# A change to a kernel

A Trainium2 kernel in Tile. Each change is traced through the code before it is run; then its result is given, and at the end why.

## The inputs

From the reference program:

~~~python
D_MODEL = 1024
BATCH = 1
SEQ = 512
DEPTH = 1
D_MIX = D_MODEL
D_A = D_MIX // 2
D_B = D_MIX - D_A
N_HEADS_A = 8
HEAD_DIM_A = D_A // N_HEADS_A
N_GROUPS_B = 8
GROUP_DIM_B = D_B // N_GROUPS_B
CHUNK = 128
CONV_WIDTH = 31
D_IN = 2 * D_A + 2 * D_B
D_FF = -(-8 * D_MODEL // (3 * 256)) * 256
N_MOD = 6
EPS = 1e-6
DEPTH_2 = 2
HEAD_DIM = 64
FOX_HEADS = 8
NSA_HEADS = 8
NSA_KV_GROUPS = 2
NSA_GROUP_SIZE = NSA_HEADS // NSA_KV_GROUPS
CMP_BLOCK = 32
CMP_STRIDE = 16
SLC_BLOCK = 64
N_SELECT = 16
WINDOW = 512
Q_BLOCK = 128
POOL_WINDOWS = (2, 4, 8, 16)
POOL_GROUP = D_MODEL // len(POOL_WINDOWS)
FFN_HIDDEN = -(-8 * D_MODEL // (3 * 256)) * 256
RMS_EPS = 1e-6
NEG_INF = -1e30
BIG = 1e30
N_EVEN = (DEPTH_2 + 1) // 2
N_ODD = DEPTH_2 // 2
MIX_WIDTH = (FOX_HEADS + NSA_HEADS) * HEAD_DIM
KV_DIM = NSA_KV_GROUPS * HEAD_DIM
IN_COLS = sum(IN_SIZES)
_drawn_inputs = setup_inputs
def setup_inputs(seed=0):
    out = dict(first_inputs(seed))
    for name, value in second_inputs(seed + 1).items():
        if name != "x":
            out[name + "_2"] = value
    return out
def setup_inputs(seed=0):
    import zlib
    import numpy as np
    out = dict(_drawn_inputs(seed))
    spreads = {}
    factors = {'b_in': 4.644, 'a_ln_g': 4.483, 'a_ln_b': 8.0, 'b_conv_b': 4.27, 'b_gn_b': 6.684}
    for name, (base, spread) in spreads.items():
        noise = np.random.default_rng([zlib.crc32(name.encode()), seed]).standard_normal(out[name].shape)
        drawn = base * np.exp(spread * noise) if base else spread * noise
        out[name] = __import__('jax').numpy.asarray(drawn.astype(out[name].dtype))
    for name, factor in factors.items():
        out[name] = (out[name] * factor).astype(out[name].dtype)
    return out
~~~

## The kernel

This version passes the check below. Parts that the changes do not touch are left out, as marked.

~~~python
from collections import deque
from contextlib import ExitStack, nullcontext
from functools import partial
import concourse.bass as bass
import concourse.tile as tile
from concourse import mybir
from concourse._compat import with_exitstack
F32 = mybir.dt.float32
F32R = mybir.dt.float32r
AF = mybir.ActivationFunctionType
OP = mybir.AluOpType
AX = mybir.AxisListType
PSUM = bass.MemoryType.PSUM
P = 128
S = 512
D = 1024
KD = 8
FF = 2816
KF = 22
KF0 = 14
HS = 256
EPS = 1e-6
HALVES = ((0, 256), (256, 512))
FULL = ((0, 512),)
NB = 41
class Ordered:
    def __init__(self, tc, eng):
        self.tc, self.eng, self.on = tc, eng, False
    def __getattr__(self, name):
        f = getattr(self.eng, name)
        def g(*a, **k):
            ins = f(*a, **k)
            if self.on:
                self.tc.keep_in_program_order(ins)
            return ins
        return g
@with_exitstack
def body(ctx: ExitStack, tc: tile.TileContext, I: dict, out, dbg=None):
    nc = tc.nc
    cp = ctx.enter_context(tc.tile_pool(name="cp", bufs=1))
    ar = ctx.enter_context(tc.tile_pool(name="ar", bufs=NB))
    tp = ctx.enter_context(tc.tile_pool(name="tp", bufs=1))
    ps = ctx.enter_context(tc.tile_pool(name="ps", bufs=1, space=PSUM))
    V, G, SC, TE = (Ordered(tc, e) for e in (nc.vector, nc.gpsimd, nc.scalar, nc.tensor))
    def ordered(on):
        V.on = SC.on = TE.on = on
    def A(name, dt=F32):
        return ar.tile([P, 2, S], dt, tag="m", name=name)
    def T(name="t"):
        return tp.tile([P, S], F32, tag="t", name=name, bufs=4)
    def SQ():
        return tp.tile([P, S], F32, tag="sq", name="sq", bufs=3)
    def ACC():
        return tp.tile([P, S], F32, tag="acc", name="acc", bufs=3)
    def small(w, name):
        return tp.tile([P, w], F32, tag=f"sm{w}", name=name, bufs=6)
    def MM():
        return ps.tile([P, S], F32, tag="mm", name="mm", bufs=4)
    def ST():
        return ps.tile([P, S], F32, tag="st", name="st", bufs=2)
    def AXP():
        return ps.tile([P, S], F32, tag="ax", name="ax", bufs=2)
    def act(o, i, f=AF.Identity, **kw):
        return SC.activation(o, i, f, **kw)
    def stt(o, a, s, b, op0, op1):
        return V.scalar_tensor_tensor(o, a, s, b, op0=op0, op1=op1)
    def tt(o, a, b, op):
        return V.tensor_tensor(o, a, b, op=op)
    def ts(o, a, s, op, s2=None, op2=None):
        if op2 is None:
            return V.tensor_scalar(o, a, s, None, op0=op)
        return V.tensor_scalar(o, a, s, s2, op0=op, op1=op2)
    def dump(name, tiles):
        if dbg is not None and name in dbg:
            for k, t in enumerate(tiles):
                nc.sync.dma_start(dbg[name][:, k, :], t)
    ident = cp.tile([P, P], F32, name="ident")
    ones = cp.tile([P, P], F32, name="ones")
    epsc = cp.tile([P, 1], F32, name="epsc")
    V.memset(ones, 1.0)
    V.memset(epsc, EPS)
    G.affine_select(ident, ones, pattern=[[-1, P]], compare_op=OP.is_equal, fill=0.0, base=0, channel_multiplier=1)
    vecs = {}
    def flat(apx):
        n = len(apx.shape)
        letters = "abcde"[:n]
        return apx.rearrange(f"{' '.join(letters)} -> ({' '.join(letters)})") if n > 1 else apx
    def load_vecs(gi, grp):
# ... lines 89 to 93 left out
        def turn():
            pt = ST()
            TE.transpose(pt[:, :r0], rt[:r0, :P], ident[:r0, :r0])
            col = cp.tile([P, r0], F32, name=f"col{gi}")
            V.tensor_copy(col, pt[:, :r0])
            c0 = 0
            for name, src, n in grp:
                vecs[name] = col[:, c0:c0 + n]
                c0 += n
        return turn
# ... lines 104 to 112 left out
    def ada_load(w, c0):
        sl = []
        for ch in range(2):
            for b in range(2):
                a = A("adaw").rearrange("p a c -> p (a c)").rearrange("p (k m) -> p k m", k=4)
                cs = slice(c0 + ch * HS, c0 + (ch + 1) * HS)
                nc.sync.dma_start(a, w[b * S:(b + 1) * S, cs].rearrange("(k p) m -> p k m", p=P))
                sl.append(a)
        return sl
    cact = cp.tile([P, KD], F32, name="cact")
    c32 = cp.tile([P, KD, 32], F32, name="c32")
    mod = cp.tile([P, 64], F32, name="mod")
    def ada_pair(sl, col, bias, bank=MM):
        pq = bank()
        for ch in range(2):
            for b in range(2):
                for j in range(4):
                    yield TE.matmul(pq[32 * j:32 * j + 32, ch * HS:(ch + 1) * HS], lhsT=c32[:, 4 * b + j, :], rhs=sl[2 * ch + b][:, j, :],
                                    start=(b == 0), stop=(b == 1))
        sb = T("adasb")
        act(sb, pq, AF.Copy)
        pt = ST()
        for j in range(4):
            yield TE.transpose(pt[:, j * P:(j + 1) * P], sb[:, j * P:(j + 1) * P], ident)
        rd = small(4, "rd")
        V.tensor_reduce(rd, pt.rearrange("p (j q r) -> p j q r", j=4, q=4)[:, :, :, 0], axis=AX.X, op=OP.add)
        tt(mod[:, col:col + 4], rd, bias, OP.add)
    X = cp.tile([P, KD, S], F32, name="X")
    class Weights:
        def __init__(self, look):
            self.look = look
            self.specs, self.loaded, self.ready, self.done = [], [], [], 0
            self.pool = False
        def plan(self, parts, kt, ncols):
            self.specs.append((parts, kt, ncols, self.pool))
        def load(self):
            parts, kt, ncols, pool = self.specs[self.done]
            n = kt * ncols
            def fl(t):
                return t.rearrange("p a c -> p (a c)")[:, :n]
            def v(t):
                return fl(t).rearrange("p (k m) -> p k m", k=kt)
# ... lines 155 to 159 left out
            def split():
                wh = A("wh", F32R)
                wl = A("wl", F32R)
                act(fl(wh), fl(raw), AF.Copy)
                (G if pool else V).tensor_tensor(fl(wl), fl(raw), fl(wh).bitcast(F32), op=OP.subtract)
                self.ready.append((v(wh), v(wl), kt))
            self.loaded.append(split)
        def _emit(self):
            if not self.loaded:
                self.load()
            self.loaded.pop(0)()
        def ahead(self, n):
            while (self.done < len(self.specs) or self.loaded) and len(self.ready) < n:
                self._emit()
        def take(self):
            r = self.take_()
            self.ahead(self.look)
            return r
        def take_(self):
            self.ahead(1)
            return self.ready.pop(0)
    W = Weights(3)
    W.pool = True
    def rows_of(w, k0, kt, c0, n):
        return w[k0 * P:(k0 + kt) * P, c0:c0 + n].rearrange("(k p) m -> p k m", p=P)
    def plan_cols(w, k0, kt, c0, n):
        W.plan([(0, P, 0, n, rows_of(w, k0, kt, c0, n))], kt, n)
# ... lines 187 to 195 left out
    for k0 in (0, 4):
        for g in range(4):
            plan_cols(I["w_out"][0], k0, 4, g * HS, HS)
    W.pool = False
    def plan_ffn(gate, up, down, pool=False):
        def gu(m):
            plan_cols(gate, 0, 8, m * P, P)
            plan_cols(up, 0, 8, m * P, P)
        def dn(m, k0, kts):
            for kt in kts:
                plan_cols(down, k0, kt, m * P, P)
                k0 += kt
# ... lines 208 to 215 left out
        for m in range(KD):
            dn(m, KF0, (8,))
    plan_ffn(I["w_ffn_in"][0][:, :FF], I["w_ffn_in"][0][:, FF:], I["w_ffn_out"][0], True)
    awi = I["attn_w_in_2"][0]
    FQ, FK, FV, FFG, NQ, KC, VC, KS, VS, KW, VW, NG = 0, 512, 1024, 1536, 1544, 2056, 2184, 2312, 2440, 2568, 2696, 2824
# ... lines 221 to 246 left out
    def wk(slabs):
        for wh, wl, kt in slabs:
            for k in range(kt):
                yield wh[:, k], wl[:, k]
    def drain(it):
        deque(it, maxlen=0)
    class Opd:
        def __init__(self, n, name, lazy=False):
            self.t = [None if lazy else A(name, F32R) for _ in range(n)]
        def mm3s(self, o, k, wh, wl, c0, c1, start, stop):
            hh, hl = self.t[k][:, 0, c0:c1], self.t[k][:, 1, c0:c1]
            yield TE.matmul(o, lhsT=wh, rhs=hh, start=start, stop=False)
            yield TE.matmul(o, lhsT=wh, rhs=hl, start=False, stop=False)
            yield TE.matmul(o, lhsT=wl, rhs=hh, start=False, stop=stop)
        def mm3(self, *a):
            drain(self.mm3s(*a))
        def put(self, k, t, c0, c1, shift=None, scale=None, eng=V):
            hh, hl = self.t[k][:, 0, c0:c1], self.t[k][:, 1, c0:c1]
            if scale is not None:
                act(hh, t, AF.Copy, scale=scale)
                stt(hl, t, scale, hh.bitcast(F32), OP.mult, OP.subtract)
            elif shift is not None:
                act(hh, t, AF.Identity, bias=shift)
                stt(hl, t, shift, hh.bitcast(F32), OP.add, OP.subtract)
            else:
                act(hh, t, AF.Copy)
                eng.tensor_tensor(hl, t, hh.bitcast(F32), op=OP.subtract)
        def tok(self, k, i):
            return self.t[k][:, 0, i * P:(i + 1) * P], self.t[k][:, 1, i * P:(i + 1) * P]
    def mm_tile(o, op, slabs, c0, c1, k0=0):
        lst = list(wk(slabs))
        for k, (wh, wl) in enumerate(lst):
            op.mm3(o, k0 + k, wh, wl, c0, c1, k == 0, k == len(lst) - 1)
    def mm_tok(o, op, slabs, i):
        lst = list(wk(slabs))
        for k, (wh, wl) in enumerate(lst):
            th, tl = op.tok(k, i)
            TE.matmul(o, lhsT=th, rhs=wh, start=(k == 0), stop=False)
            TE.matmul(o, lhsT=tl, rhs=wh, start=False, stop=False)
            TE.matmul(o, lhsT=th, rhs=wl, start=False, stop=(k == len(lst) - 1))
    def rstd(acc, c0, c1, d):
        nt = (c1 - c0) // P
        pst = ST()
        for i in range(nt):
            TE.matmul(pst[:, i:i + 1], lhsT=acc[:, c0 + i * P:c0 + (i + 1) * P], rhs=ones[:, 0:1], start=True, stop=True)
        sd = small(4, "sd")
        act(sd[:, :nt], pst[:, :nt], AF.Sqrt, scale=1.0 / d, bias=epsc)
        rs = small(4, "rs")
        V.reciprocal(rs[:, :nt], sd[:, :nt])
        return rs
    def spread(rs, n):
        psb = ST()
        for i in range(n // P):
            TE.matmul(psb[:, i * P:(i + 1) * P], lhsT=rs[:, i:i + 1].to_broadcast([P, P]), rhs=ident, start=True, stop=True)
        return psb[:, :n]
    def stats(acc, c0, c1, d):
        return spread(rstd(acc, c0, c1, d), c1 - c0)
    def acc_sq(acc, first, src, c0, c1, **kw):
        if first:
            act(acc[:, c0:c1], src, AF.Square, **kw)
        else:
            q = SQ()
            act(q[:, c0:c1], src, AF.Square, **kw)
            tt(acc[:, c0:c1], acc[:, c0:c1], q[:, c0:c1], OP.add)
    def normed(hx, acc, c0, c1, g, shift):
        psb = stats(acc, c0, c1, D)
        for k in range(KD):
            t = T()
            stt(t[:, :c1 - c0], X[:, k, c0:c1], g[:, k:k + 1], psb, OP.mult, OP.mult)
            hx.put(k, t[:, :c1 - c0], c0, c1, None if shift is None else shift[:, k:k + 1])
    adaw = [None] * 4
    W.load()
    W.load()
    for p in (0, 2):
        adaw[p] = ada_load(ada, S * p)
    W.load()
    W.load()
    for p in (1, 3):
        adaw[p] = ada_load(ada, S * p)
    turn_2 = load_vecs(2, [("cw", I["b_conv_w"], 124)])
    turn_3 = load_vecs(3, [("norm2", I["norm2_g"], 8), ("normf", I["norm_f_g"], 8), ("conv_b", I["b_conv_b"], 4), ("gn_g", I["b_gn_g"], 4),
                           ("gn_b", I["b_gn_b"], 4), ("ona", I["out_norm_a_g"], 4), ("onb", I["out_norm_b_g"], 4), ("lng", I["a_ln_g"], 4),
                           ("lnb", I["a_ln_b"], 4), ("psc", I["pool_scale_2"], 8), ("adafb", I["ada_f_b"], 16), ("pe", I["nsa_cmp_pe_2"], 32)])
    ordered(True)
    turn_c()
    act(cact, vecs["c"], AF.Silu)
    V.tensor_copy(c32, cact.unsqueeze(2).to_broadcast([P, KD, 32]))
    acc = ACC()
    pend = None
    for k in range(KD):
        pt = AXP()
        for i in range(4):
            TE.transpose(pt[:, i * P:(i + 1) * P], xt[i][:, k // 4, (k % 4) * P:(k % 4 + 1) * P], ident)
        V.tensor_copy(X[:, k, :], pt)
        if pend is not None:
            tt(acc, acc, pend, OP.add)
        if k == 0:
            act(acc, X[:, k, :], AF.Square)
        else:
            pend = SQ()
            act(pend, X[:, k, :], AF.Square)
    tt(acc, acc, pend, OP.add)
    W.ahead(2)
    turn_1()
    adab = vecs["adab"]
    p0, p2 = ada_pair(adaw[0], 0, adab[:, 0:4], AXP), ada_pair(adaw[2], 8, adab[:, 8:12], AXP)
    for _ in range(16):
        next(p0)
    rs = rstd(acc, 0, S, D)
    for _ in range(8):
        next(p2)
    rsx = ACC()
    act(rsx, spread(rs, S), AF.Copy)
    for _ in range(8):
        next(p2)
    drain(p0)
    drain(p2)
    g1 = cp.tile([P, KD], F32, name="g1")
    hx = Opd(KD, "h")
    def front(q):
        ks = slice(4 * q, 4 * q + 4)
        stt(g1[:, ks], mod[:, 8 + 4 * q:12 + 4 * q], 1.0, vecs["norm1"][:, ks], OP.add, OP.mult)
        ts_ = {}
        for k in range(4 * q, 4 * q + 5):
            if k < 4 * q + 4:
                t = ts_[k] = T()
                stt(t, X[:, k], g1[:, k:k + 1], rsx, OP.mult, OP.mult)
                act(hx.t[k][:, 0], t, AF.Identity, bias=mod[:, k:k + 1])
            if k > 4 * q:
                stt(hx.t[k - 1][:, 1], ts_[k - 1], mod[:, k - 1:k], hx.t[k - 1][:, 0].bitcast(F32), OP.add, OP.subtract)
    front(0)
    bg = deque()
    def pump(n):
        for _ in range(min(n, len(bg))):
            bg.popleft()()
    adaq = deque([(ada, S * p, 4 * p, ("adab", 4 * p)) for p in (4, 5, 6, 7, 8, 9, 10, 11)] +
                 [(I["ada_f_w"], S * p, 48 + 4 * p, ("adafb", 4 * p)) for p in range(4)])
    adal = deque()
    def ada_next(load):
        if load and adaq:
            w, c0, col, b = adaq.popleft()
            adal.append((ada_load(w, c0), col, b))
        elif not load and adal:
            sl, col, (bn, b0) = adal.popleft()
            drain(ada_pair(sl, col, vecs[bn][:, b0:b0 + 4]))
    blk = cp.tile([P, P], F32, name="blk")
    G.memset(blk, 0.0)
    for e in range(2):
        G.memset(blk[64 * e:64 * e + 64, 64 * e:64 * e + 64], 1.0 / 64)
    accB = ACC()
    cv = [A("cv"), A("cv")]
    yb = [cv[c // 2][:, c % 2] for c in range(4)]
    gl = [A("glu"), A("glu")]
    glu = [gl[c // 2][:, c % 2] for c in range(4)]
    last_tap = []
    def conv(cs, c0, c1):
        a = {}
        n = c1 - c0
        nt = n // P
        per = S // n
        banks = {}
        def first(c):
            b, o = divmod(cs.index(c), per)
            if o == 0:
                banks[b] = AXP()
            a[c] = banks[b][:, o * n:(o + 1) * n]
            with tc.issue_after(last_tap[-1]) if last_tap else nullcontext():
                ts(a[c], glu[c][:, c0:c1], cw[:, 30, c:c + 1], OP.mult, vecs["conv_b"][:, c:c + 1], OP.add)
        def tap(c, lag):
            b = max(c0, lag)
            ins = stt(a[c][:, b - c0:], glu[c][:, b - lag:c1 - lag], cw[:, 30 - lag, c:c + 1], a[c][:, b - c0:], OP.mult, OP.add)
            if lag == 30:
                last_tap.append(ins.ins)
        v = cv[cs[0] // 2][:, :, c0:c1]
        def wide(t):
            return t.rearrange("p (x t) -> p x t", x=per)
        zs = [(x0, v[:, x0:x0 + per], []) for x0 in range(0, len(cs), per)]
        def center():
            for x0, vx, z in zs:
                V.tensor_copy(vx, wide(banks[x0 // per]))
                pm = ST()
                for x in range(per):
                    TE.matmul(pm[:, x * n:(x + 1) * n], lhsT=blk, rhs=vx[:, x], start=True, stop=True)
                z.append(T("z"))
                tt(wide(z[0]), vx, wide(pm), OP.subtract)
        def scaled():
            pst = ST()
            for x0, vx, z in zs:
                q = SQ()
                act(q, z[0], AF.Square)
                for j in range(4):
                    TE.matmul(pst[:, 2 * (4 * x0 // per + j):2 * (4 * x0 // per + j) + 2], lhsT=q[:, j * P:(j + 1) * P],
                              rhs=blk.rearrange("p (e x) -> p e x", e=2)[:, :, 0], start=True, stop=True)
            m = 8 * len(zs)
            sd, rs = small(16, "sd16"), small(16, "rs16")
            act(sd[:, :m], pst[:, :m], AF.Sqrt, bias=epsc)
            V.reciprocal(rs[:, :m], sd[:, :m])
            for x0, vx, z in zs:
                pb = ST()
                for j in range(4):
                    for e in range(2):
                        r = 2 * (4 * x0 // per + j) + e
                        TE.matmul(pb[64 * e:64 * e + 64, j * P:(j + 1) * P], lhsT=rs[:, r:r + 1].to_broadcast([P, 64]), rhs=ident,
                                  start=True, stop=True)
                tt(z[0], z[0], pb, OP.mult)
        def closing():
            for x0, vx, z in zs:
                for x in range(per):
                    c = cs[x0 + x]
                    act(vx[:, x], wide(z[0])[:, x], AF.Silu, scale=vecs["gn_g"][:, c:c + 1], bias=vecs["gn_b"][:, c:c + 1])
                if per == 1:
                    acc_sq(accB, x0 == 0, vx[:, 0], c0, c1)
                else:
                    q = SQ()
                    act(wide(q), vx, AF.Square)
                    for x in range(per):
                        tt(accB[:, c0:c1], accB[:, c0:c1], wide(q)[:, x], OP.add)
        return ([partial(first, c) for c in cs] + [partial(tap, c, lag) for lag in range(1, 31) for c in cs] +
                [center, scaled, closing])
    def glu_out(c, pv, pg):
        sg = T("sg")
        act(sg, pg, AF.Sigmoid, bias=bin_[:, 12 + c:13 + c])
        stt(glu[c], pv, bin_[:, 8 + c:9 + c], sg, OP.add, OP.mult)
    def wave1():
        for h in ((0, 1), (2, 3)):
            for k in range(4):
                for x in h:
                    wh, wl, _ = sl[x]
                    yield from hx.mm3s(wave[x], k, wh[:, k], wl[:, k], 0, S, k == 0, False)
    def first_wave():
        w = wave1()
        for p in (1, 3):
            pair = ada_pair(adaw[p], 4 * p, adab[:, 4 * p:4 * p + 4], AXP)
            for n in range(16):
                yield next(pair)
                if n % 4 == 3:
                    for _ in range(4):
                        yield next(w)
            yield from pair
        yield from w
    def second_wave():
        for x in range(4):
            wh, wl, _ = sl[x]
            for k in range(4, 8):
                yield from hx.mm3s(wave[x], k, wh[:, k], wl[:, k], 0, S, False, k == 7)
    W.ahead(4)
    sl = [W.take_() for _ in range(4)]
    wave = [MM() for _ in range(4)]
    drain(first_wave())
    front(1)
    drain(second_wave())
    ordered(False)
    W.ahead(3)
    bin_ = vecs["b_in"]
    turn_2()
    turn_3()
    cw = vecs["cw"].rearrange("p (t c) -> p t c", c=4)
    for c in range(2):
        glu_out(c, wave[2 * c], wave[2 * c + 1])
    bg.extend(conv((0, 1), 0, S))
    bvs = A("bvs")
    bvb, bs = bvs[:, 0], bvs[:, 1]
    nc.sync.dma_start(bvb, I["b_in"][0:1, 512:1024].to_broadcast([P, S]))
    bs = bs.rearrange("p (h t) -> p h t", h=4)
    for e in range(2):
        nc.sync.dma_start(bs[64 * e:64 * e + 64], I["a_spatial_b"][0].rearrange("(h e) t -> e h t", e=2)[e:e + 1].to_broadcast([64, 4, P]))
    wsr = A("wsr")
    wsT = A("wsT")
    nc.sync.dma_start(wsr.rearrange("p a (h s) -> p (a h) s", h=4), I["a_spatial_w"][0].rearrange("h t s -> t h s"))
    G.affine_select(wsr, wsr, pattern=[[0, 8], [-1, P]], compare_op=OP.is_ge, fill=0.0, base=0, channel_multiplier=1)
    turn_4 = load_vecs(4, [("ng2", I["norm_g_2"], 64)])
    pump(6)
    for c in (2, 3):
        sv, sg_ = [W.take()], [W.take()]
        pv, pg = MM(), MM()
        mm_tile(pv, hx, sv, 0, S)
        pump(5)
        mm_tile(pg, hx, sg_, 0, S)
        glu_out(c, pv, pg)
        pump(9)
        ada_next(True)
    for c0, c1 in HALVES:
        bg.extend(conv((2, 3), c0, c1))
    vv = [A("vt"), A("vt")]
    vt = [vv[i // 2][:, i % 2] for i in range(4)]
    vsum = cp.tile([P, 4, 2], F32, name="vsum")
    for g in range(2):
        sl = [W.take(), W.take()]
        for i in range(4):
            pv = MM()
            mm_tok(pv[:, :HS], hx, sl, i)
            t = T("vb")
            tt(t[:, :HS], pv[:, :HS], bvb[:, g * HS:(g + 1) * HS], OP.add)
            act(vt[i][:, g * HS:(g + 1) * HS], t[:, :HS], AF.Gelu, accum_out=vsum[:, i, g:g + 1])
            pump(3)
        ada_next(False)
    for b in range(2):
        pt = ST()
        for h in range(4):
            TE.transpose(pt[:, h * P:(h + 1) * P], wsr[:, b, h * P:(h + 1) * P], ident)
        act(wsT[:, b], pt, AF.Copy)
    turn_4()
    pr = ST()
    for h in range(8):
        hp, e = divmod(h, 2)
        TE.matmul(pr[64 * e:64 * e + 64, hp * P:(hp + 1) * P], lhsT=ones[:, :64], rhs=wsT[:, h // 4, (h % 4) * P:(h % 4 + 1) * P], start=True, stop=True)
    for hp in range(4):
        stt(bs[:, hp], pr[:, hp * P:(hp + 1) * P], vecs["lnb"][:, hp:hp + 1], bs[:, hp], OP.mult, OP.add)
    nmu = cp.tile([P, 4], F32, name="nmu")
    V.tensor_reduce(nmu, vsum, axis=AX.X, op=OP.add)
    ts(nmu, nmu, -1.0 / 512, OP.mult)
    vss = cp.tile([P, 4], F32, name="vss")
    for i in range(4):
        q = SQ()
        act(q, vt[i], AF.Square, bias=nmu[:, i:i + 1], accum_out=vss[:, i:i + 1])
    act(vss, vss, AF.Sqrt, scale=1.0 / 512, bias=epsc)
    vrs = cp.tile([P, 4], F32, name="vrs")
    V.reciprocal(vrs, vss)
    tt(nmu, nmu, vrs, OP.mult)
    uu = [A("uT"), A("uT")]
    uT = [uu[c // 2][:, c % 2] for c in range(4)]
    for c in range(4):
        sl = [W.take()]
        pu = MM()
        mm_tile(pu, hx, sl, 0, S)
        act(uT[c], pu, AF.Gelu, bias=bin_[:, c:c + 1])
        act(vt[c], vt[c], AF.Identity, scale=vrs[:, c:c + 1], bias=nmu[:, c:c + 1])
        pump(7)
        if c > 1:
            ada_next(True)
    accA = ACC()
    for hp in range(4):
        pm = MM()
        for c in range(4):
            for e in range(2):
                h = 2 * hp + e
                TE.matmul(pm[64 * e:64 * e + 64, c * P:(c + 1) * P], lhsT=vt[c][:, h * 64:h * 64 + 64],
                          rhs=wsT[:, h // 4, (h % 4) * P:(h % 4 + 1) * P], start=True, stop=True)
        t = T("sp")
        stt(t.rearrange("p (c t) -> p c t", c=4), pm.rearrange("p (c t) -> p c t", c=4), vecs["lng"][:, hp:hp + 1],
            bs[:, hp].unsqueeze(1).to_broadcast([P, 4, P]), OP.mult, OP.add)
        tt(uT[hp], uT[hp], t, OP.mult)
        acc_sq(accA, hp == 0, uT[hp], 0, S)
        ada_next(False)
        if hp < 2:
            ada_next(True)
        pump(10)
    pump(max(0, len(bg) - 67))
    dump("ya", uT)
    g2 = cp.tile([P, KD], F32, name="g2")
    stt(g2, mod[:, 32:40], 1.0, vecs["norm2"], OP.add, OP.mult)
    gf = cp.tile([P, KD], F32, name="gf")
    hy = Opd(KD, "hy")
    def hy_put(k0, acc_, src, g, c0, c1, eng):
        psb = stats(acc_, c0, c1, 512)
        for k in range(4):
            t = T()
            n = c1 - c0
            stt(t[:, :n], src[k][:, c0:c1], g[:, k:k + 1], psb, OP.mult, OP.mult)
            hy.put(k0 + k, t[:, :n], c0, c1, eng=eng)
    def halved(ms):
        return [(m, c0, c1) for c0, c1 in HALVES for m in ms]
    def run(seq, n_of, step, close, before_b=None):
        left = {h: n_of for h in HALVES}
        for m, c0, c1 in seq:
            step(m, c0, c1)
            for h in HALVES:
                if c0 <= h[0] and h[1] <= c1:
                    left[h] -= 1
                    if left[h] == 0:
                        if h == HALVES[1]:
                            W.ahead(6)
                        close(*h)
    def lazy(per):
        cache = {}
        def get(m):
            if m not in cache:
                cache[m] = [W.take() for _ in range(per)]
            return cache[m]
        return get
    def gate_up_step(op, hid, get):
        def f(m, c0, c1):
            n = c1 - c0
            sl = get(m)
            if hid.t[m] is None:
                hid.t[m] = A("hid", F32R)
            pg, pu = MM(), MM()
            mm_tile(pg[:, :n], op, sl[:1], c0, c1)
            mm_tile(pu[:, :n], op, sl[1:], c0, c1)
            t = T("silu")
            act(t[:, :n], pg[:, :n], AF.Silu)
            p = T("prod")
            tt(p[:, :n], t[:, :n], pu[:, :n], OP.mult)
            hid.put(m, p[:, :n], c0, c1)
        return f
    def ffn(op, dn0, dn1, close, mid=None, each=None):
        hid = Opd(KF, "hid", lazy=True)
        get = lazy(2)
        gu = gate_up_step(op, hid, get)
# ... lines 646 to 651 left out
        def down0(m):
            o = MM()
            mm_tile(o, hid, [W.take(), W.take()], 0, S)
            dn0(m, o)
# ... lines 656 to 663 left out
        def down1(m, c0, c1):
            o = MM()
            mm_tile(o[:, :c1 - c0], hid, get2(m), c0, c1, KF0)
            dn1(m, o[:, :c1 - c0], c0, c1)
        run([(m, 0, S) for m in range(3)] + halved(range(3, KD)), KD, down1, close)
    def plain_ffn(op, gate, nxt, each):
        accx = ACC()
        def dn0(m, o):
            stt(X[:, m], o, gate[:, m:m + 1], X[:, m], OP.mult, OP.add)
        def dn1(m, o, c0, c1):
            stt(X[:, m, c0:c1], o, gate[:, m:m + 1], X[:, m, c0:c1], OP.mult, OP.add)
            acc_sq(accx, m == 0, X[:, m, c0:c1], c0, c1)
        ffn(op, dn0, dn1, lambda c0, c1: nxt(accx, c0, c1), each=each)
    class Post:
        def __init__(self, g, nxt, last=False):
            self.mg = [A("mg") for _ in range(4)]
            self.g, self.nxt = g, nxt
            self.accm = ACC()
            self.accx = None if last else ACC()
        def m(self, k, c0, c1):
            return self.mg[k // 2][:, k % 2, c0:c1]
        def close(self, c0, c1):
            psb = stats(self.accm, c0, c1, D)
            for k in range(0, KD, 2):
                t = T()
                for kk in range(k, k + 2):
                    stt(t[:, (kk - k) * HS:(kk - k + 1) * HS], self.m(kk, c0, c1), self.g[:, kk:kk + 1], psb, OP.mult, OP.mult)
                tt(X[:, k:k + 2, c0:c1], X[:, k:k + 2, c0:c1], t.rearrange("p (k t) -> p k t", k=2), OP.add)
                if self.accx is not None:
                    for kk in range(k, k + 2):
                        acc_sq(self.accx, kk == 0, X[:, kk, c0:c1], c0, c1)
            self.nxt(self.accx, c0, c1)
    def post_ffn(op, g, nxt, last=False, mid=None):
        st = {}
        def dn0(m, o):
            if "p" not in st:
                st["p"] = Post(g, nxt, last)
            act(st["p"].m(m, 0, S), o, AF.Copy)
        def dn1(m, o, c0, c1):
            p = st["p"]
            mv = p.m(m, c0, c1)
            tt(mv, mv, o, OP.add)
            acc_sq(p.accm, m == 0, mv, c0, c1)
        ffn(op, dn0, dn1, lambda c0, c1: st["p"].close(c0, c1), mid)
    def post_proj(mm, g, scale, nxt, one=False):
        p = Post(g, nxt)
        def step(m, c0, c1):
            o = MM()
            ov = o[:, :c1 - c0]
            mm(ov, m, c0, c1)
            if scale is None:
                act(p.m(m, c0, c1), ov, AF.Copy)
            else:
                act(p.m(m, c0, c1), ov, AF.Copy, scale=scale[:, m:m + 1])
            acc_sq(p.accm, m == 0, p.m(m, c0, c1), c0, c1)
        run(halved(range(KD)) if one else halved(range(4)) + halved(range(4, KD)), KD, step, p.close)
    nx = {}
    def to_norm(g, shift=None):
        nx["h"] = None
        def f(accx, c0, c1):
            if c0 == 0:
                nx["h"] = Opd(KD, "h")
            normed(nx["h"], accx, c0, c1, g, shift)
        return f
    accx = ACC()
    n2 = to_norm(g2, mod[:, 24:32])
    slabs = {}
    for c0, c1 in HALVES:
        hy_put(0, accA, uT, vecs["ona"], c0, c1, G)
        banks = [MM() for _ in range(4)]
        for k0 in (0, 4):
            if k0:
                pump(max(0, len(bg) - 65) if c0 == 0 else len(bg))
                hy_put(4, accB, yb, vecs["onb"], c0, c1, V)
            for g in range(4):
                if (k0, g) not in slabs:
                    slabs[k0, g] = W.take()
                wh, wl, _ = slabs[k0, g]
                for e in range(2):
                    m = 2 * g + e
                    ov = banks[g][:, e * HS:(e + 1) * HS]
                    cs = slice(e * P, (e + 1) * P)
                    for k in range(4):
                        for n, ins in enumerate(hy.mm3s(ov, k0 + k, wh[:, k, cs], wl[:, k, cs], c0, c1, k0 + k + e == 0, k0 + k + e == 8)):
                            if k0 + k + n == 0:
                                tc.keep_in_program_order(ins)
                    pump(4)
                for m in (2 * g, 2 * g + 1) if k0 else ():
                    stt(X[:, m, c0:c1], banks[g][:, (m % 2) * HS:(m % 2 + 1) * HS], mod[:, 16 + m:17 + m], X[:, m, c0:c1], OP.mult, OP.add)
                    acc_sq(accx, m == 0, X[:, m, c0:c1], c0, c1)
        n2(accx, c0, c1)
    dump("yb", yb)
    dump("x1", [X[:, k] for k in range(KD)])
    ng2 = vecs["ng2"].rearrange("p (l i k) -> p l i k", l=2, i=4)
    def to_block2(accx, c0, c1):
        psb = stats(accx, c0, c1, D)
        if c0 == 0:
            nx["h"], nx["acc"] = Opd(KD, "h"), ACC()
            stt(gf, mod[:, 56:64], 1.0, vecs["normf"], OP.add, OP.mult)
        for k in range(KD):
            t = T()
            n = c1 - c0
            stt(t[:, :n], X[:, k, c0:c1], gf[:, k:k + 1], psb, OP.mult, OP.mult)
            act(X[:, k, c0:c1], t[:, :n], AF.Identity, bias=mod[:, 48 + k:49 + k])
            acc_sq(nx["acc"], k == 0, X[:, k, c0:c1], c0, c1)
        normed(nx["h"], nx["acc"], c0, c1, ng2[:, 0, 0], None)
    def ada_rest(m):
        if m < 9:
            ada_next(True)
        if 3 < m < 10:
            ada_next(False)
    plain_ffn(nx["h"], mod[:, 40:48], to_block2, ada_rest)
    dump("xf", [X[:, k] for k in range(KD)])
    hu = nx["h"]
    kvt = A("kvt")
    ks, kw = kvt[:, 0], kvt[:, 1]
    t2 = A("t2")
    get4 = lazy(1)
    def evac_kv(m, o, c0, c1):
        if m >= 2:
            V.tensor_copy(kvt[:, m - 2, c0:c1], o)
            return
        rv = t2[:, m].rearrange("p (g t) -> p g t", g=2)
        ov = o.rearrange("p (t r) -> p r t", r=2)
        for g in range(2):
            for q in range(2):
                V.tensor_copy(rv[64 * q:64 * q + 64, g, c0 // 2:c1 // 2], ov[64 * g:64 * g + 64, q, :])
    for m, c0, c1 in halved(range(4)):
        o = MM()
        mm_tile(o[:, :HS], hu, get4(m), c0, c1)
        evac_kv(m, o[:, :HS], c0, c1)
    vsw = A("vsw")
    ffz = cp.tile([P, 4, 8], F32, name="ffz")
    gat = cp.tile([P, 4, 24], F32, name="gat")
    sl = [W.take() for _ in range(3)]
    for i in range(4):
        o = MM()
        mm_tok(o[:, :288], hu, sl, i)
        V.tensor_copy(vsw[:, i // 2, (i % 2) * HS:(i % 2 + 1) * HS], o[:, :HS])
        V.tensor_copy(ffz[:, i, :], o[:, 256:264])
        act(gat[:, i, :], o[:, 264:288], AF.Sigmoid)
    def pair_proj(dst, scale=None):
        o = MM()
        mm_tile(o, hu, [W.take()], 0, S)
        if scale is None:
            V.tensor_copy(dst, o)
        else:
            act(dst, o, AF.Copy, scale=scale)
# ... lines 812 to 815 left out
    bfb = cp.tile([P, 8], F32, name="bfb")
    nc.scalar.dma_start(bfb, I["fox_b_f_2"].to_broadcast([P, 8]))
    lf = cp.tile([P, 4, 8], F32, name="lf")
    e1 = cp.tile([P, 4, 8], F32, name="e1")
    e2 = cp.tile([P, 4, 8], F32, name="e2")
    e3 = cp.tile([P, 4, 8], F32, name="e3")
    tt(ffz, ffz, bfb.unsqueeze(1).to_broadcast([P, 4, 8]), OP.add)
    ts(e1, ffz, 0.0, OP.min)
    ts(e2, ffz, 0.0, OP.max)
    tt(e2, e1, e2, OP.subtract)
    act(e2, e2, AF.Exp)
    ts(e3, e2, 1.0, OP.add)
    act(lf, e3, AF.Ln)
    tt(lf, e1, lf, OP.subtract)
    stt(e1, e3, 1.0, e2, OP.subtract, OP.subtract)
    V.reciprocal(e3, e3)
    tt(e1, e1, e3, OP.mult)
    tt(lf, lf, e1, OP.add)
    misc = A("misc")
    ut, crow = misc[:, 0], misc[:8, 1]
    G.memset(ut, 1.0)
    G.affine_select(ut[:, :P], ut[:, :P], pattern=[[1, P]], compare_op=OP.is_ge, fill=0.0, base=0, channel_multiplier=-1)
    pc = AXP()
    for j in range(4):
        TE.matmul(pc[:8, j * P:], lhsT=lf[:, j, :], rhs=ut[:, :S - j * P], start=(j == 0), stop=(j == 3))
    V.tensor_copy(crow, pc[:8, :])
    pt = AXP()
    for i in range(4):
        TE.transpose(pt[:, 8 * i:8 * i + 8], crow[:, i * P:(i + 1) * P], ident[:8, :8])
    nct = cp.tile([P, 4, 8], F32, name="nct")
# ... lines 846 to 849 left out
    dist, vcp = dv[:, 0], dv[:, 1]
    G.iota(dist, pattern=[[-1, S]], base=384, channel_multiplier=1, allow_small_or_imprecise_dtypes=True)
    G.affine_select(dist, dist, pattern=[[-1, S]], compare_op=OP.is_ge, fill=1e33, base=384, channel_multiplier=1)
    pe = vecs["pe"].rearrange("p (b j) -> p b j", b=2)
    kcT = cp.tile([P, 32], F32, name="kcT")
    V.memset(kcT, 0.0)
    V.memset(vcp, 0.0)
    w2 = cp.tile([64, 2, 64], F32, name="w2")
    nc.scalar.dma_start(w2, I["nsa_cmp_w2_2"][0].rearrange("b e d -> e b d"))
    for b in range(2):
# ... lines 860 to 863 left out
        for q in range(2):
            for g in range(2):
                tt(xx[:, 8 * q:8 * q + 8, 31 * g:31 * g + 31], t2v[:, :, g, q:q + 31],
                   pe[:, b, 8 * q:8 * q + 8].unsqueeze(2).to_broadcast([P, 8, 31]), OP.add)
        ph = AXP()
        for j in range(16):
            TE.matmul(ph[:64, :62], lhsT=w1[:, j, :], rhs=xx[:, j, :], start=(j == 0), stop=(j == 15))
        gz = T("gz")
        act(gz[:64, :62], ph[:64, :62], AF.Gelu_apprx_tanh)
        pk = AXP()
        if b == 0:
            for g in range(2):
                TE.matmul(pk[64 * g:64 * g + 64, :31], lhsT=w2[:, 0, :], rhs=gz[:64, 31 * g:31 * g + 31], start=True, stop=True)
            V.tensor_copy(kcT[:, :31], pk[:, :31])
        else:
            for r in range(4):
                for g in range(2):
                    TE.matmul(pk[32 * r:32 * r + 31, 64 * g:64 * g + 64], lhsT=gz[:64, 31 * g:31 * g + 31], rhs=w2[:, 1, :],
                              start=True, stop=True, tile_position=(0, 32 * r))
                V.tensor_copy(vcp.rearrange("p (g r d) -> p g r d", g=2, r=4)[32 * r:32 * r + 31, :, r, :],
                              pk[32 * r:32 * r + 31, :P].rearrange("p (g d) -> p g d", g=2))
    slope = [2.0 ** -(h + 1) for h in range(8)]
    dcm = cp.tile([P, 4, 32], F32, name="dcm")
    G.iota(dcm, pattern=[[P, 4], [-16, 32]], base=-31, channel_multiplier=1, allow_small_or_imprecise_dtypes=True)
    G.affine_select(dcm, dcm, pattern=[[P, 4], [-16, 32]], compare_op=OP.is_ge, fill=1e33, base=-31, channel_multiplier=1)
    ptc = A("ptc")
    def compressed(i):
        o = [AXP(), AXP()]
        for h in range(8):
            g, r = divmod(h, 4)
            TE.matmul(o[g][:, 32 * r:32 * r + 32], lhsT=nq[r][64 * g:64 * g + 64, i * P:(i + 1) * P], rhs=kcT[64 * g:64 * g + 64, :],
                      start=True, stop=True)
        lg = T("lg")
        for h in range(8):
            stt(lg[:, 32 * h:32 * h + 32], dcm[:, i], slope[h], o[h // 4][:, 32 * (h % 4):32 * (h % 4) + 32], OP.mult, OP.add)
        lv = lg[:, :HS].rearrange("p (h n) -> p h n", h=8)
        mn = small(8, "mnc")
# ... lines 901 to 904 left out
        sm = small(8, "smc")
        V.tensor_reduce(sm, lv, axis=AX.X, op=OP.add)
        ts(sm, sm, 1e-30, OP.max)
        V.reciprocal(sm, sm)
        tt(sm, sm, gat[:, i, :].rearrange("p (h b) -> p h b", b=3)[:, :, 0], OP.mult)
        tt(lv, lv, sm.unsqueeze(2).to_broadcast([P, 8, 32]), OP.mult)
        tq = AXP()
        for g in range(2):
            TE.transpose(tq[:, g * P:(g + 1) * P], lg[:, g * P:(g + 1) * P], ident)
# ... lines 914 to 916 left out
    BLK = ((1, 384), (2, 0), (1, 0), (0, 0))
    def parts(big_, sm_):
        f = big_.rearrange("p a c -> p (a c)")
        return [f[:, 0:512], f[:, 512:1024], sm_]
    def scores(u):
        q, k, r0, bias, gate = u
        bw = parts(A("pw"), SQ())
        sc = [MM(), MM(), MM()]
        for i in (3, 2, 0, 1):
            b, off = BLK[i]
            w = P * (i + 1)
            TE.matmul(sc[b][:, off:off + w], lhsT=q[r0:r0 + 64, i * P:(i + 1) * P], rhs=k[r0:r0 + 64, :w], start=True, stop=True)
        bt = bias(bw)
        mn, sm = small(4, "mn"), small(4, "sm")
        pv = [None] * 4
        for i in (3, 2, 0, 1):
            b, off = BLK[i]
            w = P * (i + 1)
            p = bw[b][:, off:off + w]
            V.tensor_tensor_reduce(out=p, in0=sc[b][:, off:off + w], in1=bt[i], scale=1.0, scalar=1e30, op0=OP.add, op1=OP.min,
                                   accum_out=mn[:, i:i + 1])
            act(p, p, AF.Exp, bias=mn[:, i:i + 1], scale=-1.0, accum_out=sm[:, i:i + 1])
            pv[i] = p
        ts(sm, sm, 1e-30, OP.max)
        V.reciprocal(sm, sm)
        if gate is not None:
# ... lines 943 to 946 left out
    def transposed(pv):
        tw = parts(A("pt"), ACC())
        spots = [[(0, i, i * P) for i in range(4)], [(1, i, (i - 1) * P) for i in range(1, 4)] + [(3, 3, 384)], [(2, 2, 0), (2, 3, P)]]
        for b in range(3):
            o = AXP()
            for j, i, off in spots[b]:
                TE.transpose(o[:, off:off + P], pv[i][:, j * P:(j + 1) * P], ident)
# ... lines 954 to 959 left out
    def fox_bias(h):
        def f(bw):
            cb = AXP()
            TE.matmul(cb, lhsT=oneh[:, h, :], rhs=crow, start=True, stop=True)
            bt = [None] * 4
            for i in (3, 2, 0, 1):
# ... lines 966 to 983 left out
    for g in range(2):
        for i in range(4):
            def fv_step(g=g, i=i):
                if g not in fvs:
                    fvs[g] = [W.take(), W.take()]
                o = MM()
                mm_tok(o[:, :HS], hu, fvs[g], i)
                act(fv[i][:, g * HS:(g + 1) * HS], o[:, :HS], AF.Copy)
# ... lines 992 to 994 left out
    for p in range(4):
        st = {}
        def nsa_bias(e, p=p, st=st):
            def f(bw):
                if "t" not in st:
                    st["t"] = A("alibi")
                    for ee in range(2):
                        G.tensor_scalar(st["t"][:, ee], dist, slope[p + 4 * ee], None, op0=OP.mult)
                return [st["t"][:, e, 384 - P * i:S] for i in range(4)]
            return f
        br = []
        for bi, kk in enumerate((ks, kw)):
# ... lines 1007 to 1011 left out
            br.append(us)
        groups.append((p, True, p, br))
    for p in range(4):
        us = []
        for e in range(2):
            h = 2 * p + e
            us.append(((fq[p], fk[p], 64 * e, fox_bias(h), None), (lambda j, h=h: fv[j][:, h * 64:h * 64 + 64])))
        groups.append((4 + p, False, p, [us]))
    ot = Opd(KD, "ot", lazy=True)
    units_ = []
    for gi, (k, cmpb, p, br) in enumerate(groups):
# ... lines 1023 to 1026 left out
    def pv_pair(n):
        gi, bi, e, u, vf = units_[n]
        k, cmpb, p, br = groups[gi]
        first = bi == 0
        last = bi == len(br) - 1
        if first:
            acc_o[gi] = ST()
            if cmpb:
                for ee in range(2):
                    TE.matmul(acc_o[gi][64 * ee:64 * ee + 64, :], lhsT=vcp[:, (4 * ee + p) * 64:(4 * ee + p + 1) * 64], rhs=ptc[:, ee],
                              start=True, stop=False)
        o = acc_o[gi]
        for j in range(4):
# ... lines 1040 to 1042 left out
        if last:
            ot.t[k] = A("ot", F32R)
            ot.put(k, o, 0, S)
    nu = len(units_)
    for s in range(nu + 2):
        if s < nu:
# ... lines 1049 to 1058 left out
    geta = lazy(1)
    post_proj(lambda o, m, c0, c1: mm_tile(o, ot, geta(m), c0, c1), ng2[:, 0, 1], None, to_norm(ng2[:, 0, 2]))
    dump("ha0", [X[:, k] for k in range(KD)])
    icnt = cp.tile([P, 4, 16], F32, name="icnt")
    bands = {}
    def build_bands():
        G.iota(icnt, pattern=[[0, 4], [1, 16]], base=1, channel_multiplier=0, allow_small_or_imprecise_dtypes=True)
        for lv in range(4):
            ts(icnt[:, lv, :], icnt[:, lv, :], float(2 << lv), OP.min)
# ... lines 1068 to 1082 left out
    def to_pool(accx, c0, c1):
# ... lines 1084 to 1087 left out
        for i in range(i0, i0 + 2):
            x_ = A("xs")
            xs.append(x_)
            for j in range(2):
                o = AXP()
                for kk in range(4):
                    TE.transpose(o[:, kk * P:(kk + 1) * P], X[:, 4 * j + kk, i * P:(i + 1) * P], ident)
                act(x_[:, j], o, AF.Copy, scale=rs[:, i - i0:i - i0 + 1])
        def xk(i, k):
            return xs[i][:, k // 4, (k % 4) * P:(k % 4 + 1) * P]
# ... lines 1098 to 1110 left out
    def pool_mm(o, m, c0, c1):
        g, e = divmod(m, 2)
        wh, wl, _ = getp(g)[0]
        for kk in range(2):
            cs = slice(e * P, (e + 1) * P)
            plh.mm3(o, 2 * g + kk, wh[:, kk, cs], wl[:, kk, cs], c0, c1, kk == 0, kk == 1)
    post_proj(pool_mm, ng2[:, 1, 1], vecs["psc"], to_norm(ng2[:, 1, 2]), one=True)
    dump("ha1", [X[:, k] for k in range(KD)])
    def to_out(accx, c0, c1):
        for i in range(c0 // P, c1 // P):
            for j in range(2):
                o = AXP()
                for k in range(4):
                    TE.transpose(o[:, k * P:(k + 1) * P], X[:, 4 * j + k, i * P:(i + 1) * P], ident)
                t = T("ob")
                if j:
                    act(t, o, AF.Copy)
                else:
                    V.tensor_copy(t, o)
                nc.sync.dma_start(out[0, i * P:(i + 1) * P, j * S:(j + 1) * S], t)
    post_ffn(nx["h"], ng2[:, 1, 3], to_out, last=True)
_OUT = (1, 512, 1024)
def kernel(**inputs):
# ... lines 1134 to 1138 left out
    for name, a in inputs.items():
        a = np.ascontiguousarray(a)
        arrays[f"in_{name}_dram"] = a
        args[name] = nc.dram_tensor(f"in_{name}_dram", a.shape, mybir.dt.from_np(a.dtype), kind="ExternalInput").ap()
    out = nc.dram_tensor("out_0_dram", _OUT, F32, kind="ExternalOutput").ap()
# ... lines 1144 to 1148 left out
~~~

## The check

Each version is built for the chip and then run in the instruction-level simulator with its race detector on. The run must end, and the outputs must be finite and agree with the reference within bounds. A version can fail by a data race, a semaphore race, a deadlock, NaN or inf, wrong values, a read of memory that it has not written, or a refusal by the build. The simulator fills memory that was never written with NaN and refuses most reads of bytes that still belong to an earlier tile. Tile gives a tile its slot at its first write; tiles of one tag take their slots in the order in which the code first writes them, while other ready work may be reordered; a deadlock over slots is found when the kernel is built.

## Change 1, to the kernel above

~~~diff
--- before.py
+++ after.py
@@ -382,13 +382,13 @@
     adaq = deque([(ada, S * p, 4 * p, ("adab", 4 * p)) for p in (4, 5, 6, 7, 8, 9, 10, 11)] +
                  [(I["ada_f_w"], S * p, 48 + 4 * p, ("adafb", 4 * p)) for p in range(4)])
     adal = deque()
-    def ada_next(load):
+    def ada_next(load, bank=MM):
         if load and adaq:
             w, c0, col, b = adaq.popleft()
             adal.append((ada_load(w, c0), col, b))
         elif not load and adal:
             sl, col, (bn, b0) = adal.popleft()
-            drain(ada_pair(sl, col, vecs[bn][:, b0:b0 + 4]))
+            drain(ada_pair(sl, col, vecs[bn][:, b0:b0 + 4], bank))
     blk = cp.tile([P, P], F32, name="blk")
     G.memset(blk, 0.0)
     for e in range(2):
@@ -538,7 +538,7 @@
             t = T("vb")
             tt(t[:, :HS], pv[:, :HS], bvb[:, g * HS:(g + 1) * HS], OP.add)
             act(vt[i][:, g * HS:(g + 1) * HS], t[:, :HS], AF.Gelu, accum_out=vsum[:, i, g:g + 1])
-            pump(3)
+            pump(5)
         ada_next(False)
     for b in range(2):
         pt = ST()
@@ -571,7 +571,7 @@
         mm_tile(pu, hx, sl, 0, S)
         act(uT[c], pu, AF.Gelu, bias=bin_[:, c:c + 1])
         act(vt[c], vt[c], AF.Identity, scale=vrs[:, c:c + 1], bias=nmu[:, c:c + 1])
-        pump(7)
+        pump(10)
         if c > 1:
             ada_next(True)
     accA = ACC()
@@ -587,14 +587,11 @@
             bs[:, hp].unsqueeze(1).to_broadcast([P, 4, P]), OP.mult, OP.add)
         tt(uT[hp], uT[hp], t, OP.mult)
         acc_sq(accA, hp == 0, uT[hp], 0, S)
+    pump(max(0, len(bg) - 68))
+    for _ in range(2):
         ada_next(False)
-        if hp < 2:
-            ada_next(True)
-        pump(10)
-    pump(max(0, len(bg) - 67))
+        ada_next(True)
     dump("ya", uT)
-    g2 = cp.tile([P, KD], F32, name="g2")
-    stt(g2, mod[:, 32:40], 1.0, vecs["norm2"], OP.add, OP.mult)
     gf = cp.tile([P, KD], F32, name="gf")
     hy = Opd(KD, "hy")
     def hy_put(k0, acc_, src, g, c0, c1, eng):
@@ -726,7 +723,6 @@
             normed(nx["h"], accx, c0, c1, g, shift)
         return f
     accx = ACC()
-    n2 = to_norm(g2, mod[:, 24:32])
     slabs = {}
     for c0, c1 in HALVES:
         hy_put(0, accA, uT, vecs["ona"], c0, c1, G)
@@ -734,6 +730,12 @@
         for k0 in (0, 4):
             if k0:
                 pump(max(0, len(bg) - 65) if c0 == 0 else len(bg))
+                if c0 == 0:
+                    ada_next(False, AXP)
+                    ada_next(False, AXP)
+                    g2 = cp.tile([P, KD], F32, name="g2")
+                    stt(g2, mod[:, 32:40], 1.0, vecs["norm2"], OP.add, OP.mult)
+                    n2 = to_norm(g2, mod[:, 24:32])
                 hy_put(4, accB, yb, vecs["onb"], c0, c1, V)
             for g in range(4):
                 if (k0, g) not in slabs:
~~~

### Trace

1. Hunks in order.
- `ada_next` gains `bank=MM` and passes it to `ada_pair`, choosing the PSUM tag of `pq`.
- vt loop: `pump(3)` becomes `pump(5)`, 8 trips.
- uT loop: `pump(7)` becomes `pump(10)`, 4 trips.
- hp loop loses its ada calls and `pump(10)`; after it come `pump(len(bg) - 68)` and two `ada_next(False)`, `ada_next(True)` rounds. `g2` is removed here. Tags `mm`, `st`, `t`, `m`, `ax`; tile `mod`.
- `n2 = to_norm(...)` is removed before the w_out loop.
- At `k0 == 4`, `c0 == 0`: two `ada_next(False, AXP)` (tag `ax`, 2 slots), then `g2` and `n2`.

2. Contents of `bg`. `conv((0,1),0,S)` gives 2 first + 60 taps + 3 = 65 items (call it C1). Each half of `conv((2,3),...)` gives 65 (C2, C3).
- Pumps before C2 and C3 are queued: 6 + 2·14 = 34, leaving 31. After the extension: 161.
- vt loop: 8·5 = 40, leaving 121. This takes the 31 of C1 (closing included) and 9 of C2: 2 first, 7 taps.
- uT loop: 40, leaving 81. C2 has issued 49.
- `pump(81 - 68)` = 13, leaving 68 = center, scaled, closing of C2, plus 65 of C3. All 62 first and tap items of C2 are issued.
- The old code gives 161 − 24 − 28 − 40 = 69, then `pump(2)` to 67, with center issued. The new constant leaves center one step later.

3. The w_out loop, `c0 == 0`, `k0 == 0`. `pump(4)` sits inside `for e`, inside `for g`: 8 calls, 32 items. 68 − 32 = 36. Issued: center, scaled, closing of C2, then 2 first and 27 taps of C3. At `k0 == 4`, `max(0, 36 - 65)` = 0. So C3's bank is live when the new ada calls come. Its remaining 33 taps and center, scaled, closing are traced later: 32 taps in `k0 == 4`, then the last tap, center, scaled and closing in the first `pump(4)` of `c0 == 256`.

4. Tag `ax`, 2 slots. C1 has `per = 1`: two banks, both released by its center. C2 has `per = 2`: one bank, released after `V.tensor_copy(vx, wide(banks[...]))` in center, traced in the first `pump(4)` of step 3. C3 has one bank, held until the second half. Order of first writes: C1a, C1b, C2, C3, pqA, pqB. C3 takes one slot, pqA takes C2's slot once center has read it, pqB takes pqA's slot after `act(sb, pq, AF.Copy)`. Does pqA's release need anything later? It needs a `T` slot only (step 6). C3 needs nothing held by pqB. Two slots suffice. With `MM` the four `banks` would be held until the `stt` that reads `mod[:, 16 + m]`; the `AXP` argument avoids that.

5. Ada sequence. Queue: p = 4..11, then f0..f3.
- c in (2,3): load 4, 5. vt loop: compute 4, 5. uT loop: load 6, 7.
- New rounds: compute 6, load 8, compute 7, load 9. In the w_out loop: compute 8, 9.
- The old code computed 6, 7, 8, 9 in the hp loop and loaded 8, 9, so `adaq` holds 10, 11, f0..f3 and `adal` is empty at `ada_rest` in both versions.
- `mod[:, 32:40]` is written by p = 8 (cols 32:36) and p = 9 (36:40), both traced just before `stt(g2, mod[:, 32:40], ...)`. `mod[:, 24:32]` comes from p = 6, 7, `mod[:, 16:24]` from p = 4, 5. `n2` is bound in the first half before `n2(accx, c0, c1)` and persists for the second. `nx["h"] = None` still precedes its first set.
- Compute 6 and 7 use `MM` before `banks` exist; the `pm` tiles are released by their `stt`.

6. Tag `t`, 4 slots, in order: 4 `sp`, adasb6, adasb7, four `t` of `hy_put(0)`, z of C2, adasb8, adasb9, four `t` of `hy_put(4)`. z lives from center to closing, which are traced together in one `pump(4)`. Each adasb is released by its four transposes, which need an `st` slot.

7. Tag `st`, 2 slots, in order: pt6, pt7, `pst`, `psb` of `hy_put(0)`, C2's `pm`, `pst`, `pb`, pt8, pt9, `pst`, `psb` of `hy_put(4)`. Each is read by instructions that need only earlier tiles, the next `t` or a `small` tile (`sd`, `rd`). `psb` of `hy_put(0)` is held over four `stt`, whose `t` slots come from `sp` and adasb tiles already freeable. In the old code C2's `pm` came before `psb`; now after, waiting at most for `pst`, released by the Sqrt. No cycle forms.

8. PSUM written-bits. The w_out groups use `start` only at `k0 + k + e == 0` per bank. Do the new `start=(b == 0)` matmuls clear those bits? They target `pq` in an `ax` slot, a different bank from the `mm` tiles, and the Trainium skill, PSUM — Partial Sum Buffer, says a first matmul clears only the bank holding its output. Within `pq`, ch 0 finishes b = 0, 1 per quadrant before ch 1 starts, in trace order; `ordered(False)` holds, and these writes go to the same tile and bank as with `MM`. The later tiles in that slot begin with `start=True` or an engine write. C3's bank is written by VectorE only, so stale bits do not affect it.

9. `accB` and `yb`. `hy_put(4, accB, yb, ..., 0, 256)` needs C1 closing (writes all of `accB` first via `acc_sq(accB, x0 == 0, ...)`) and C2 closing; both are traced earlier. For the second half `pump(len(bg))` finds C3 closed. C2's center writes `cv[1][:, :, 0:256]` before its reads. `last_tap`: C3's first follows C2's last taps, already traced.

10. Tag `m`, 41 slots. New pressure: the 8 `adaw` tiles of p = 8, 9 stay live into the w_out loop. Live at `k0 == 0`: `cv` 2, `gl` 2 (the first may be released), `uu` 2, `hy` tiles 0..3 written 4, adaw 8, w_out slabs up to 4 taken plus 3 ahead at 2 tiles each = 14, raw loads a few. `hx`, `vv`, `bvs`, `wsr`, `wsT` are released after the hp loop. About 32 to 35. At `k0 == 4` the adaw tiles are consumed first, since their compute needs no `m` tile, then `hy` 4..7 and further slabs arrive. The peak after that is 8 slabs (16) + lookahead 6 + `hy` 8 + `Opd` 8 and is not raised by this change. Part of `load` is left out, so raw tiles are not counted exactly. During the hp loop, adaw 6, 7 (8 tiles) are held with `uu`, `vv`, `bvs`, `wsT`, `cv[0]`, `gl[1]` (8), three ready slabs (6) and `hx` (8) until the last uT matmul: 30.

11. Space. `g2` in `cp` is the same 32 bytes per partition, only declared later. Operands are unchanged in kind: `pq` is read by ScalarE from PSUM.

12. Weighing. No read precedes its write, and the `ax`, `st`, `t` chains close. The riskiest new access is pqA and pqB sharing one `ax` slot while C3 holds the other; it is closed by C2's center being traced in the first `pump(4)` and by `act(sb, pq, AF.Copy)` releasing pqA. The residual risk is a slot deadlock on tag `m`, counted below 41. The forecast is a pass.

Verdict before the run: it passes the check (chance of passing: 80 in 100).

### Result

The version passed the check.

## Why change 1 passed

A near version deadlocked:

~~~text
DeadlockException: Deadlock detected!
Tile mm_1735 (needed by I-1736, InstMatmult from kernel.py::32) is waiting for a slot of tag 'mm' (without tag= or offset=, a tile's tag is its name) of pool 'ps' (bufs=4); all of that tag's slots are held by mm_1548, mm_1549, mm_1550, mm_1551.
If the tiles on a line above must be live at the same time, raise bufs= for their tag or give some of them another tag.
  line 1146, in kernel: with tile.TileContext(nc) as tc:
~~~

From that version to this one:

~~~diff
--- before.py
+++ after.py
@@ -383,5 +383,5 @@
                  [(I["ada_f_w"], S * p, 48 + 4 * p, ("adafb", 4 * p)) for p in range(4)])
     adal = deque()
-    def ada_next(load):
+    def ada_next(load, bank=MM):
         if load and adaq:
             w, c0, col, b = adaq.popleft()
@@ -389,5 +389,5 @@
         elif not load and adal:
             sl, col, (bn, b0) = adal.popleft()
-            drain(ada_pair(sl, col, vecs[bn][:, b0:b0 + 4]))
+            drain(ada_pair(sl, col, vecs[bn][:, b0:b0 + 4], bank))
     blk = cp.tile([P, P], F32, name="blk")
     G.memset(blk, 0.0)
@@ -732,6 +732,6 @@
                 pump(max(0, len(bg) - 65) if c0 == 0 else len(bg))
                 if c0 == 0:
-                    ada_next(False)
-                    ada_next(False)
+                    ada_next(False, AXP)
+                    ada_next(False, AXP)
                     g2 = cp.tile([P, KD], F32, name="g2")
                     stt(g2, mod[:, 32:40], 1.0, vecs["norm2"], OP.add, OP.mult)
~~~

The tight spot is the pair of `ada_next(False, AXP)` calls at `k0 == 4`, `c0 == 0`. There `banks = [MM() for _ in range(4)]` holds all four `mm` slots in mid-accumulation.

The deciding rules are Tile's: tiles of one tag are first written in code order, as the check states, and a slot frees only after the last access of its tile.

The near version left `pq = bank()` on `MM`. Its message shows `mm_1735` (likely that `pq`) waiting on `mm_1548` to `mm_1551` (likely `banks`). The banks free only after the `k0 == 4` matmuls. Those need `hy_put(4, ...)`, whose `T()` and `ST()` tiles come after `adasb` and `pt` of the ada pair, and these need `pq`. That cycle is found at build, so no program results. In the original kernel these `MM` calls ran in the hp loop, before `banks` existed.

`AXP` breaks the cycle. `ax` has two slots. The second-half conv bank holds one. The other frees at `V.tensor_copy(vx, wide(banks[x0 // per]))`, issued by the first `pump(4)` from 68 items. The first `pq` frees at `act(sb, pq, AF.Copy)` for the second.

`g2` follows both writes of `mod[:, 32:40]`. Chip: not run.

The trace in hindsight. Step 4 decided it: two `ax` slots suffice and `MM` would meet the held `banks`. It did not follow that cycle through tags `t` and `st`. The pump and ada counts recount correctly.

Step 12, "counted below 41", is false. Step 10's peak of 16 + 6 + 8 + 8 = 38 omits `cv` (2) and `uu` (2), both read in the second half: 42 in code order, 43 with `gl[1]`, whose last tap now follows the first `n2`. Step 10's "is not raised by this change" is therefore false too: in the original kernel all taps were traced before that `n2`, so the count in code order rises from 42 to 43. The pass shows no deadlock, likely because second-half `hy_put(0, ...)` frees `uu`.

Step 10 rested on left-out `load` lines. Step 8 assumed Tile keeps ch 0 before ch 1 in `pq`; the simulator's values agree, chip not run.

To carry over. When a matmul block moves inside a loop that holds every slot of a PSUM tag for an open accumulation, check which tag its tile takes and whether the holders' release needs tiles of other tags written after it. For the substitute tag, count its live tiles at that point and find the read that frees a slot.
